# A change to a kernel

A Trainium2 kernel in Tile. Each change is traced through the code before it is run; then its result is given, and at the end why.

## The reference

~~~python
import numpy as np
def setup_inputs():
    batch, seq, dim = 16, 512, 1024
    num_loras = 8
    return {
        "x": np.random.randn(batch, seq, dim).astype(np.float32),
        "router_weights": np.random.randn(dim, num_loras).astype(np.float32),
    }
def reference(x: np.ndarray, router_weights: np.ndarray) -> np.ndarray:
    logits = np.matmul(x, router_weights)
    exp_logits = np.exp(logits - np.max(logits, axis=-1, keepdims=True))
    return (exp_logits / np.sum(exp_logits, axis=-1, keepdims=True)).astype(np.float32)
import numpy as _np_drawn
_drawn = setup_inputs
def setup_inputs():
    _np_drawn.random.seed(160462276)
    return _drawn()
~~~

## The kernel

This version passes the check below.

~~~python
from contextlib import ExitStack
import concourse.bass as bass
import concourse.tile as tile
from concourse import bass_utils, mybir
from concourse.masks import make_identity
from concourse._compat import with_exitstack
@with_exitstack
def kernel_body(
    ctx: ExitStack,
    tc: tile.TileContext,
    x: bass.AP,
    router_weights: bass.AP,
    out: bass.AP,
):
    nc = tc.nc
    P = 128
    B, S, D = x.shape
    D2, N = router_weights.shape
    assert D2 == D
    M = B * S
    fp32 = mybir.dt.float32
    bf16 = mybir.dt.bfloat16
    Exp = mybir.ActivationFunctionType.Exp
    X = mybir.AxisListType.X
    ALU = mybir.AluOpType
    Q, L, T = 4, 32, 4
    G = M // (T * P)
    GB = 4
    NB = G // GB
    W = D // 2
    WB = W // L
    KO = D // P
    TAIL_T = T - 1
    assert G * T * P == M and NB * GB == G
    x_v = x.rearrange("b s d -> (b s) d").rearrange("(t p g) d -> t p g d", t=T, p=P)
    out_v = out.rearrange("b s n -> (b s) n").rearrange(
        "(t q l g) n -> t l q g n", t=T, q=Q, l=L
    )
    out_tail = out.rearrange("b s n -> (b s) n").rearrange("(t p g) n -> t p g n", t=T, p=P)
    const = ctx.enter_context(tc.tile_pool(name="const", bufs=1))
    xpool = ctx.enter_context(tc.tile_pool(name="x", bufs=9))
    xtail = ctx.enter_context(tc.tile_pool(name="xtail", bufs=1))
    tpool = ctx.enter_context(tc.tile_pool(name="xt", bufs=2))
    xtp = ctx.enter_context(tc.tile_pool(name="xT", bufs=2))
    sm = ctx.enter_context(tc.tile_pool(name="sm", bufs=2))
    ps_lt = ctx.enter_context(tc.tile_pool(name="ps_lt", bufs=2, space=bass.MemoryType.PSUM))
    ps_out = ctx.enter_context(tc.tile_pool(name="ps_out", bufs=2, space=bass.MemoryType.PSUM))
    ps_t = ctx.enter_context(tc.tile_pool(name="ps_t", bufs=2, space=bass.MemoryType.PSUM))
    ps_lg = ctx.enter_context(tc.tile_pool(name="ps_lg", bufs=1, space=bass.MemoryType.PSUM))
    LAST = NB - 1
    TAIL_LOADS = [2, 1, 1]
    with tc.manual_schedule():
        xs = {}
        tail = []
        ident_bf = const.tile([P, P], bf16)
        ident = const.tile([P, P], fp32)
        for nb in range(NB):
            for t in range(T):
                if nb == LAST and t == TAIL_T:
                    g = nb * GB
                    for i, r in enumerate(TAIL_LOADS):
                        xb = xtail.tile([P, r, D], bf16, name=f"xl{i}", tag=f"xl{i}")
                        nc.gpsimd.dma_start(out=xb[:], in_=x_v[t, :, g:g + r, :])
                        tail += [(xb, k) for k in range(r)]
                        g += r
                    continue
                xb = xpool.tile([P, GB, D], bf16, name="xb")
                if nb == 0 and t == 0:
                    for k in range(GB):
                        nc.gpsimd.dma_start(out=xb[:, k, :], in_=x_v[t, :, k, :])
                else:
                    nc.gpsimd.dma_start(out=xb[:], in_=x_v[t, :, nb * GB:(nb + 1) * GB, :])
                xs[nb, t] = xb
                if nb == 0 and t == 0:
                    make_identity(nc, ident)
        w_blk = const.tile([P, WB, 2 * N], fp32)
        w_nat = const.tile([P, KO, N], fp32)
        wv = router_weights.rearrange("(b i two) n -> i b (two n)", i=L, two=2)
        for q in range(Q):
            nc.sync.dma_start(out=w_blk[q * L:(q + 1) * L], in_=wv)
        nc.sync.dma_start(
            out=w_nat[:], in_=router_weights.rearrange("(ko ki) n -> ki ko n", ki=P)
        )
        wd = const.tile([P, WB, 2, Q * N], bf16)
        nc.vector.memset(wd[:], 0.0)
        for q in range(Q):
            nc.vector.tensor_copy(
                out=wd[q * L:(q + 1) * L, :, :, q * N:(q + 1) * N],
                in_=w_blk[q * L:(q + 1) * L].rearrange("p b (two n) -> p b two n", two=2),
            )
        w_bf = const.tile([P, KO, N], bf16)
        nc.vector.tensor_copy(out=w_bf[:], in_=w_nat[:])
        nc.vector.tensor_copy(out=ident_bf[:], in_=ident[:])
        fold = const.tile([P, Q * N], fp32)
        nc.vector.reduce_sum(
            fold[:], ident[:].rearrange("p (c j) -> p j c", c=Q), axis=X
        )
        outv = const.tile([P, Q, G, N], fp32)
        out_t = const.tile([P, GB, N], fp32)
        def softmax(lg, rows, dst, np_):
            shape = [np_] + rows
            ax = X
            mx = sm.tile([P] + rows + [1], fp32, name="mx")
            nc.vector.reduce_max(mx[:np_, ..., 0], lg, axis=ax)
            ex = sm.tile([P] + rows + [N], fp32, name="ex")
            nc.vector.tensor_tensor(
                out=ex[:np_], in0=lg, in1=mx[:np_].broadcast_to(shape + [N]), op=ALU.subtract
            )
            ev = sm.tile([P] + rows + [N], fp32, name="ev")
            nc.scalar.activation(ev[:np_], ex[:np_], func=Exp)
            ssum = sm.tile([P] + rows + [1], fp32, name="ssum")
            nc.vector.reduce_sum(ssum[:np_, ..., 0], ev[:np_], axis=ax)
            inv = sm.tile([P] + rows + [1], fp32, name="inv")
            nc.vector.reciprocal(inv[:np_], ssum[:np_])
            nc.vector.tensor_tensor(
                out=dst, in0=ev[:np_], in1=inv[:np_].broadcast_to(shape + [N]), op=ALU.mult
            )
        xts = {}
        def turn(nb, t):
            if t == 0:
                xts[nb] = tpool.tile([P, T, GB, W], fp32, name="xt")
            nc.vector.transpose(
                out=xts[nb][:, t].rearrange("p g w -> p (g w)"),
                in_=xs[nb, t][:].rearrange("p g d -> p (g d)").bitcast(fp32),
            )
        def logits(nb, nt):
            lt = ps_lt.tile([P, T, GB, L], fp32, name="lt")
            xv = xts[nb][:].rearrange("p t g w -> p (t g w)").bitcast(bf16).rearrange(
                "p (t g b l two) -> p t g b l two", t=T, g=GB, b=WB, two=2
            )
            steps = 2 * WB
            for s in range(steps):
                b, two = divmod(s, 2)
                c = s % Q
                nc.tensor.matmul(
                    lt[c * L:(c + 1) * L, 0:nt],
                    lhsT=wd[:, b, two, :],
                    rhs=xv[:, 0:nt, :, b, :, two],
                    start=(s < Q),
                    stop=(s >= steps - Q),
                )
            return lt
        def back(nb, nt, lt):
            lts = sm.tile([P, GB, T, L], fp32, name="lts")
            nc.scalar.copy(lts[:, :, 0:nt, :].rearrange("p g t l -> p t g l"), lt[:, 0:nt])
            po = ps_out.tile([P, GB, Q, N], fp32, name="po")
            for g in range(GB):
                nc.tensor.matmul(
                    po[0:nt * L, g].rearrange("p q n -> p (q n)"),
                    lhsT=lts[:, g, 0:nt, :],
                    rhs=fold[:],
                    start=True,
                    stop=True,
                )
            softmax(
                po[0:nt * L],
                [GB, Q],
                outv[0:nt * L, :, nb * GB:(nb + 1) * GB, :].rearrange("p q g n -> p g q n"),
                nt * L,
            )
        def store(g0, g1, t, eng):
            eng.dma_start(
                out=out_v[t, :, :, g0:g1, :], in_=outv[t * L:(t + 1) * L, :, g0:g1, :]
            )
        lt = {}
        for nb in range(NB):
            nt = T if nb < LAST else TAIL_T
            for t in range(nt):
                turn(nb, t)
                if t == 1 and nb > 0:
                    back(nb - 1, T, lt.pop(nb - 1))
            lt[nb] = logits(nb, nt)
        for t in range(T):
            store(0, LAST * GB, t, nc.sync)
        lg = ps_lg.tile([P, GB, N], fp32, name="lg")
        def project(j, xT):
            for ko in range(KO):
                nc.tensor.matmul(
                    lg[:, j, :], lhsT=xT[:, ko, :], rhs=w_bf[:, ko, :],
                    start=(ko == 0), stop=(ko == KO - 1),
                )
        pend = None
        for j, (xb, k) in enumerate(tail):
            pt = ps_t.tile([P, KO, P], bf16, name="pt")
            for ko in range(KO):
                nc.tensor.transpose(pt[:, ko, :], xb[:, k, ko * P:(ko + 1) * P], ident_bf[:])
            xT = xtp.tile([P, KO, P], bf16, name="xT")
            nc.vector.tensor_copy(out=xT[:], in_=pt[:])
            if pend is not None:
                project(*pend)
            if j == 0:
                back(LAST, TAIL_T, lt.pop(LAST))
                for t in range(TAIL_T):
                    store(LAST * GB, G, t, nc.sync)
            pend = (j, xT)
        project(*pend)
        softmax(lg[:], [GB], out_t[:], P)
        nc.scalar.dma_start(out=out_tail[TAIL_T, :, LAST * GB:G, :], in_=out_t[:])
_INS = ['x', 'router_weights']
_OUTS = [((16, 512, 8), 'float32')]
def kernel(**inputs):
    import numpy as _np
    import concourse.bacc as _bacc
    import concourse.tile as _tile
    from concourse import mybir as _mybir
    from concourse.bass_utils import run_bass_kernel_spmd as _run
    nc = _bacc.Bacc("TRN2", target_bir_lowering=False, num_devices=1)
    arrays, args = {}, []
    for name in _INS:
        a = _np.ascontiguousarray(inputs[name])
        if a.dtype.kind in "iu":
            a = a.astype(_np.int64)
        arrays[f"in_{name}_dram"] = a
        args.append(nc.dram_tensor(f"in_{name}_dram", a.shape, _mybir.dt.from_np(a.dtype), kind="ExternalInput").ap())
    for i, (shape, dtype) in enumerate(_OUTS):
        dt = _mybir.dt.from_np(_np.dtype(dtype))
        args.append(nc.dram_tensor(f"out_{i}_dram", shape, dt, kind="ExternalOutput").ap())
    with _tile.TileContext(nc) as tc:
        kernel_body(tc, *args)
    r = _run(nc, [arrays], core_ids=[0])
    got = tuple(r.results[0][f"out_{i}_dram"] for i in range(len(_OUTS)))
    return got[0]
~~~

## The check

Each version is built for the chip and then run in the instruction-level simulator with its race detector on. The run must end, and the outputs must be finite and agree with the reference within bounds. A version can fail by a data race, a semaphore race, a deadlock, NaN or inf, wrong values, a read of memory that it has not written, or a refusal by the build. The simulator fills memory that was never written with NaN and refuses most reads of bytes that still belong to an earlier tile. Tile gives a tile its slot at its first write; tiles of one tag take their slots in the order in which the code first writes them, while other ready work may be reordered; a deadlock over slots is found when the kernel is built.

## Change 1, to the kernel above

~~~diff
--- before.py
+++ after.py
@@ -26,104 +26,141 @@
     Q, L, T = 4, 32, 4
     G = M // (T * P)
     GB = 4
-    NB = G // GB
+    NB = G // GB - 1
     W = D // 2
     WB = W // L
     KO = D // P
-    TAIL_T = T - 1
-    assert G * T * P == M and NB * GB == G
+    assert G * T * P == M and (NB + 1) * GB == G
     x_v = x.rearrange("b s d -> (b s) d").rearrange("(t p g) d -> t p g d", t=T, p=P)
     out_v = out.rearrange("b s n -> (b s) n").rearrange(
         "(t q l g) n -> t l q g n", t=T, q=Q, l=L
     )
-    out_tail = out.rearrange("b s n -> (b s) n").rearrange("(t p g) n -> t p g n", t=T, p=P)
+    out_tail = out.rearrange("b s n -> (b s) n").rearrange("(t p g) n -> p t g n", t=T, p=P)
+    TAIL = [(0, 0, 4), (1, 0, 2), (1, 2, 2), (2, 0, 2), (2, 2, 1), (2, 3, 1)]
+    TAIL += [(3, k, 1) for k in range(GB)]
+    blocks = [(t, k) for t in range(T) for k in range(GB)]
+    NT = len(blocks)
+    GROUPS = [8, 7, 1]
     const = ctx.enter_context(tc.tile_pool(name="const", bufs=1))
-    xpool = ctx.enter_context(tc.tile_pool(name="x", bufs=9))
-    xtail = ctx.enter_context(tc.tile_pool(name="xtail", bufs=1))
+    bpool = ctx.enter_context(tc.tile_pool(name="xb", bufs=6))
+    tail_pool = ctx.enter_context(tc.tile_pool(name="xtail", bufs=1))
     tpool = ctx.enter_context(tc.tile_pool(name="xt", bufs=2))
-    xtp = ctx.enter_context(tc.tile_pool(name="xT", bufs=2))
+    xtp = ctx.enter_context(tc.tile_pool(name="xT", bufs=4))
     sm = ctx.enter_context(tc.tile_pool(name="sm", bufs=2))
-    ps_lt = ctx.enter_context(tc.tile_pool(name="ps_lt", bufs=2, space=bass.MemoryType.PSUM))
-    ps_out = ctx.enter_context(tc.tile_pool(name="ps_out", bufs=2, space=bass.MemoryType.PSUM))
-    ps_t = ctx.enter_context(tc.tile_pool(name="ps_t", bufs=2, space=bass.MemoryType.PSUM))
-    ps_lg = ctx.enter_context(tc.tile_pool(name="ps_lg", bufs=1, space=bass.MemoryType.PSUM))
-    LAST = NB - 1
-    TAIL_LOADS = [2, 1, 1]
+    ps_lt = ctx.enter_context(tc.tile_pool(name="ps_lt", bufs=1, space=bass.MemoryType.PSUM))
+    ps_out = ctx.enter_context(tc.tile_pool(name="ps_out", bufs=1, space=bass.MemoryType.PSUM))
+    ps_t = ctx.enter_context(tc.tile_pool(name="ps_t", bufs=3, space=bass.MemoryType.PSUM))
+    ps_lg = ctx.enter_context(tc.tile_pool(name="ps_lg", bufs=2, space=bass.MemoryType.PSUM))
+    ps_f = ctx.enter_context(tc.tile_pool(name="ps_f", bufs=1, space=bass.MemoryType.PSUM))
     with tc.manual_schedule():
-        xs = {}
-        tail = []
+        xf = const.tile([P, GB, D], fp32)
+        nc.sync.dma_start(out=xf[:], in_=x_v[0, :, 0:GB, :])
+        w16 = const.tile([WB, L, 2 * N], fp32)
+        w8 = const.tile([KO, P, N], fp32)
+        nc.scalar.dma_start(
+            out=w8[:], in_=router_weights.rearrange("(ko ki) n -> ko ki n", ko=KO)
+        )
+        nc.scalar.dma_start(
+            out=w16[:], in_=router_weights.rearrange("(b i two) n -> b i (two n)", b=WB, two=2)
+        )
+        ident = const.tile([P, P], fp32)
         ident_bf = const.tile([P, P], bf16)
-        ident = const.tile([P, P], fp32)
+        filler = const.tile([P, 512], bf16)
+        wd = const.tile([P, WB, 2, Q * N], bf16)
+        xbs = {(0, 0): bpool.tile([P, GB, D], bf16, name="xb")}
+        nc.scalar.copy(xbs[0, 0][:], xf[:])
+        n_sw = 0
         for nb in range(NB):
             for t in range(T):
-                if nb == LAST and t == TAIL_T:
-                    g = nb * GB
-                    for i, r in enumerate(TAIL_LOADS):
-                        xb = xtail.tile([P, r, D], bf16, name=f"xl{i}", tag=f"xl{i}")
-                        nc.gpsimd.dma_start(out=xb[:], in_=x_v[t, :, g:g + r, :])
-                        tail += [(xb, k) for k in range(r)]
-                        g += r
+                if (nb, t) == (0, 0):
                     continue
-                xb = xpool.tile([P, GB, D], bf16, name="xb")
-                if nb == 0 and t == 0:
-                    for k in range(GB):
-                        nc.gpsimd.dma_start(out=xb[:, k, :], in_=x_v[t, :, k, :])
-                else:
-                    nc.gpsimd.dma_start(out=xb[:], in_=x_v[t, :, nb * GB:(nb + 1) * GB, :])
-                xs[nb, t] = xb
-                if nb == 0 and t == 0:
+                xb = bpool.tile([P, GB, D], bf16, name="xb")
+                nc.gpsimd.dma_start(out=xb[:], in_=x_v[t, :, nb * GB:(nb + 1) * GB, :])
+                xbs[nb, t] = xb
+                n_sw += 1
+                if n_sw == 2:
                     make_identity(nc, ident)
-        w_blk = const.tile([P, WB, 2 * N], fp32)
-        w_nat = const.tile([P, KO, N], fp32)
-        wv = router_weights.rearrange("(b i two) n -> i b (two n)", i=L, two=2)
+                    nc.gpsimd.memset(wd[:], 0.0)
+                    nc.gpsimd.memset(filler[:], 0.5)
+        tail = {}
+        for i, (t, k0, r) in enumerate(TAIL):
+            xb = tail_pool.tile([P, r, D], bf16, name=f"xl{i}", tag=f"xl{i}")
+            g = NB * GB + k0
+            nc.gpsimd.dma_start(out=xb[:], in_=x_v[t, :, g:g + r, :])
+            for k in range(r):
+                tail[t, k0 + k] = xb[:, k, :]
+        nc.vector.tensor_copy(out=ident_bf[:], in_=ident[:])
+        lg = ps_lg.tile([P, 8, N], fp32, name="lg")
+        for n in range(N):
+            nc.tensor.transpose(lg[:, n, :], w8[:, :, n], ident[0:KO, 0:KO])
+        w_bf = const.tile([P, KO, N], bf16)
+        nc.vector.tensor_copy(out=w_bf[:], in_=lg[:].rearrange("p n ko -> p ko n"))
+        w16q = const.tile([WB, Q, L, 2 * N], fp32)
         for q in range(Q):
-            nc.sync.dma_start(out=w_blk[q * L:(q + 1) * L], in_=wv)
-        nc.sync.dma_start(
-            out=w_nat[:], in_=router_weights.rearrange("(ko ki) n -> ki ko n", ki=P)
+            nc.vector.tensor_copy(out=w16q[:, q], in_=w16[:])
+        lt = ps_lt.tile([P, T, GB, L], fp32, name="lt")
+        wt = lt[:].rearrange("p t g l -> p (t g l)")[:, 0:2 * N * WB].rearrange(
+            "p (two n b) -> p two n b", two=2, n=N
         )
-        wd = const.tile([P, WB, 2, Q * N], bf16)
-        nc.vector.memset(wd[:], 0.0)
+        for two in range(2):
+            for n in range(N):
+                nc.tensor.transpose(
+                    wt[:, two, n, :],
+                    w16q[:, :, :, two * N + n].rearrange("b q i -> b (q i)"),
+                    ident[0:WB, 0:WB],
+                )
         for q in range(Q):
-            nc.vector.tensor_copy(
-                out=wd[q * L:(q + 1) * L, :, :, q * N:(q + 1) * N],
-                in_=w_blk[q * L:(q + 1) * L].rearrange("p b (two n) -> p b two n", two=2),
-            )
-        w_bf = const.tile([P, KO, N], bf16)
-        nc.vector.tensor_copy(out=w_bf[:], in_=w_nat[:])
-        nc.vector.tensor_copy(out=ident_bf[:], in_=ident[:])
+            for two in range(2):
+                nc.vector.tensor_copy(
+                    out=wd[q * L:(q + 1) * L, :, two, q * N:(q + 1) * N],
+                    in_=wt[q * L:(q + 1) * L, two].rearrange("p n b -> p b n"),
+                )
         fold = const.tile([P, Q * N], fp32)
         nc.vector.reduce_sum(
             fold[:], ident[:].rearrange("p (c j) -> p j c", c=Q), axis=X
         )
-        outv = const.tile([P, Q, G, N], fp32)
-        out_t = const.tile([P, GB, N], fp32)
-        def softmax(lg, rows, dst, np_):
-            shape = [np_] + rows
-            ax = X
+        outv = const.tile([P, Q, NB * GB, N], fp32)
+        out_t = const.tile([P, T, GB, N], fp32)
+        spare = ps_f.tile([P, 512], fp32)
+        def fill(n):
+            for _ in range(n):
+                nc.tensor.matmul(
+                    spare[:], lhsT=filler[:, 0:P], rhs=filler[:], start=True, stop=True
+                )
+        def softmax_steps(lg, rows, dst, last=None):
             mx = sm.tile([P] + rows + [1], fp32, name="mx")
-            nc.vector.reduce_max(mx[:np_, ..., 0], lg, axis=ax)
             ex = sm.tile([P] + rows + [N], fp32, name="ex")
-            nc.vector.tensor_tensor(
-                out=ex[:np_], in0=lg, in1=mx[:np_].broadcast_to(shape + [N]), op=ALU.subtract
-            )
             ev = sm.tile([P] + rows + [N], fp32, name="ev")
-            nc.scalar.activation(ev[:np_], ex[:np_], func=Exp)
             ssum = sm.tile([P] + rows + [1], fp32, name="ssum")
-            nc.vector.reduce_sum(ssum[:np_, ..., 0], ev[:np_], axis=ax)
             inv = sm.tile([P] + rows + [1], fp32, name="inv")
-            nc.vector.reciprocal(inv[:np_], ssum[:np_])
-            nc.vector.tensor_tensor(
-                out=dst, in0=ev[:np_], in1=inv[:np_].broadcast_to(shape + [N]), op=ALU.mult
-            )
+            shape = [P] + rows + [N]
+            def peak():
+                nc.vector.reduce_max(mx[..., 0], lg, axis=X)
+            def power():
+                nc.vector.tensor_tensor(
+                    out=ex[:], in0=lg, in1=mx[:].broadcast_to(shape), op=ALU.subtract
+                )
+                nc.scalar.activation(ev[:], ex[:], func=Exp)
+            def total():
+                nc.vector.reduce_sum(ssum[..., 0], ev[:], axis=X)
+            def recip():
+                nc.vector.reciprocal(inv[:], ssum[:])
+            def scale():
+                nc.vector.tensor_tensor(
+                    out=dst, in0=ev[:], in1=inv[:].broadcast_to(shape), op=ALU.mult
+                )
+                if last is not None:
+                    last()
+            return [peak, power, total, recip, scale]
         xts = {}
         def turn(nb, t):
             if t == 0:
                 xts[nb] = tpool.tile([P, T, GB, W], fp32, name="xt")
             nc.vector.transpose(
                 out=xts[nb][:, t].rearrange("p g w -> p (g w)"),
-                in_=xs[nb, t][:].rearrange("p g d -> p (g d)").bitcast(fp32),
+                in_=xbs[nb, t][:].rearrange("p g d -> p (g d)").bitcast(fp32),
             )
-        def logits(nb, nt):
+        def logits(nb):
             lt = ps_lt.tile([P, T, GB, L], fp32, name="lt")
             xv = xts[nb][:].rearrange("p t g w -> p (t g w)").bitcast(bf16).rearrange(
                 "p (t g b l two) -> p t g b l two", t=T, g=GB, b=WB, two=2
@@ -133,69 +170,128 @@
                 b, two = divmod(s, 2)
                 c = s % Q
                 nc.tensor.matmul(
-                    lt[c * L:(c + 1) * L, 0:nt],
+                    lt[c * L:(c + 1) * L],
                     lhsT=wd[:, b, two, :],
-                    rhs=xv[:, 0:nt, :, b, :, two],
+                    rhs=xv[:, :, :, b, :, two],
                     start=(s < Q),
                     stop=(s >= steps - Q),
                 )
             return lt
-        def back(nb, nt, lt):
+        def copy_out(lt):
             lts = sm.tile([P, GB, T, L], fp32, name="lts")
-            nc.scalar.copy(lts[:, :, 0:nt, :].rearrange("p g t l -> p t g l"), lt[:, 0:nt])
+            nc.scalar.copy(lts[:].rearrange("p g t l -> p t g l"), lt[:])
+            return lts
+        def back(nb, lts):
             po = ps_out.tile([P, GB, Q, N], fp32, name="po")
             for g in range(GB):
                 nc.tensor.matmul(
-                    po[0:nt * L, g].rearrange("p q n -> p (q n)"),
-                    lhsT=lts[:, g, 0:nt, :],
+                    po[:, g].rearrange("p q n -> p (q n)"),
+                    lhsT=lts[:, g],
                     rhs=fold[:],
                     start=True,
                     stop=True,
                 )
-            softmax(
-                po[0:nt * L],
-                [GB, Q],
-                outv[0:nt * L, :, nb * GB:(nb + 1) * GB, :].rearrange("p q g n -> p g q n"),
-                nt * L,
+            def stored():
+                if nb == NB - 1:
+                    for t in range(T):
+                        nc.sync.dma_start(
+                            out=out_v[t, :, :, 0:NB * GB, :], in_=outv[t * L:(t + 1) * L]
+                        )
+            return softmax_steps(
+                po[:], [GB, Q],
+                outv[:, :, nb * GB:(nb + 1) * GB, :].rearrange("p q g n -> p g q n"), stored,
             )
-        def store(g0, g1, t, eng):
-            eng.dma_start(
-                out=out_v[t, :, :, g0:g1, :], in_=outv[t * L:(t + 1) * L, :, g0:g1, :]
+        lt = None
+        later = []
+        for nb in range(NB):
+            for t in range(T):
+                turn(nb, t)
+                if lt is not None:
+                    if t == 0:
+                        later = back(nb - 1, copy_out(lt))
+                    else:
+                        for _ in range(2):
+                            if later:
+                                later.pop(0)()
+            lt = logits(nb)
+        first = [sum(GROUPS[:i]) for i in range(len(GROUPS))]
+        group_of = {a + i: (gr, i) for gr, a in enumerate(first) for i in range(GROUPS[gr])}
+        lgs = {}
+        late = {}
+        def project(j, xT, kos=range(KO)):
+            gr, i = group_of[j]
+            if gr not in lgs:
+                lgs[gr] = ps_lg.tile([P, 8, N], fp32, name="lg")
+            for ko in kos:
+                nc.tensor.matmul(
+                    lgs[gr][:, i, :], lhsT=xT[:, ko, :], rhs=w_bf[:, ko, :],
+                    start=(ko == 0), stop=(ko == KO - 1),
+                )
+            return gr if i == GROUPS[gr] - 1 else None
+        def rows_of(gr):
+            flat = out_t[:].rearrange("p t g n -> p (t g) n")
+            return flat[:, first[gr]:first[gr] + GROUPS[gr], :]
+        def store_tail(t0, t1):
+            nc.sync.dma_start(
+                out=out_tail[:, t0:t1, NB * GB:G, :].rearrange("p t g n -> p t (g n)"),
+                in_=out_t[:, t0:t1].rearrange("p t g n -> p t (g n)"),
             )
-        lt = {}
-        for nb in range(NB):
-            nt = T if nb < LAST else TAIL_T
-            for t in range(nt):
-                turn(nb, t)
-                if t == 1 and nb > 0:
-                    back(nb - 1, T, lt.pop(nb - 1))
-            lt[nb] = logits(nb, nt)
-        for t in range(T):
-            store(0, LAST * GB, t, nc.sync)
-        lg = ps_lg.tile([P, GB, N], fp32, name="lg")
-        def project(j, xT):
+        def done(gr):
+            stored = (lambda: store_tail(0, 2)) if gr == 0 else None
+            later.extend(softmax_steps(lgs[gr][:, 0:GROUPS[gr], :], [GROUPS[gr]], rows_of(gr), stored))
+        pend = []
+        def project_next():
+            gr = project(*pend.pop(0))
+            if gr is not None:
+                done(gr)
+        lts = copy_out(lt)
+        for j, tk in enumerate(blocks):
+            xb = tail[tk]
+            pt = ps_t.tile([P, KO, P], bf16, name="pt")
+            xT = xtp.tile([P, KO, P], bf16, name="xT")
+            if j == NT - 1:
+                while pend:
+                    project_next()
+                for step in later[:2]:
+                    step()
+                del later[:2]
+                H = KO // 2
+                for h in range(2):
+                    for ko in range(h * H, (h + 1) * H):
+                        nc.tensor.transpose(pt[:, ko, :], xb[:, ko * P:(ko + 1) * P], ident_bf[:])
+                    nc.vector.tensor_copy(
+                        out=xT[:, h * H:(h + 1) * H, :], in_=pt[:, h * H:(h + 1) * H, :]
+                    )
+                for h in range(2):
+                    project(j, xT, range(h * H, (h + 1) * H))
+                break
             for ko in range(KO):
-                nc.tensor.matmul(
-                    lg[:, j, :], lhsT=xT[:, ko, :], rhs=w_bf[:, ko, :],
-                    start=(ko == 0), stop=(ko == KO - 1),
-                )
-        pend = None
-        for j, (xb, k) in enumerate(tail):
-            pt = ps_t.tile([P, KO, P], bf16, name="pt")
-            for ko in range(KO):
-                nc.tensor.transpose(pt[:, ko, :], xb[:, k, ko * P:(ko + 1) * P], ident_bf[:])
-            xT = xtp.tile([P, KO, P], bf16, name="xT")
+                nc.tensor.transpose(pt[:, ko, :], xb[:, ko * P:(ko + 1) * P], ident_bf[:])
             nc.vector.tensor_copy(out=xT[:], in_=pt[:])
-            if pend is not None:
-                project(*pend)
-            if j == 0:
-                back(LAST, TAIL_T, lt.pop(LAST))
-                for t in range(TAIL_T):
-                    store(LAST * GB, G, t, nc.sync)
-            pend = (j, xT)
-        project(*pend)
-        softmax(lg[:], [GB], out_t[:], P)
-        nc.scalar.dma_start(out=out_tail[TAIL_T, :, LAST * GB:G, :], in_=out_t[:])
+            if later:
+                later.pop(0)()
+            pend.append((j, xT))
+            if len(pend) > 2:
+                project_next()
+            if j == 1:
+                later = back(NB - 1, lts) + later
+            if j < NT - 2:
+                fill(2)
+        for step in later[:2]:
+            step()
+        del later[:2]
+        gr = len(GROUPS) - 1
+        lg1 = lgs[gr][:, 0, :]
+        low = sm.tile([P, 1], fp32, name="low")
+        nc.vector.reduce_max(low[:], lg1, axis=X, negate=True)
+        ev1 = sm.tile([P, N], fp32, name="ev1")
+        s1 = sm.tile([P, 1], fp32, name="s1")
+        nc.scalar.activation(ev1[:], lg1, func=Exp, bias=low[:], accum_out=s1[:])
+        for step in later:
+            step()
+        nc.vector.reciprocal(s1[:], s1[:])
+        nc.vector.tensor_scalar_mul(rows_of(gr)[:, 0, :], ev1[:], s1[:])
+        store_tail(2, 4)
 _INS = ['x', 'router_weights']
 _OUTS = [((16, 512, 8), 'float32')]
 def kernel(**inputs):
~~~

### Trace

1. Hunks in order.
   - Sizes: `NB` becomes 16//4 − 1 = 3. `TAIL_T` goes. `out_tail` becomes `p t g n`. `TAIL`, `blocks` (16) and `GROUPS = [8, 7, 1]` appear.
   - Pools: `xb` has 6 slots, `xT` 4. PSUM has `ps_lt` 1, `ps_out` 1, `ps_t` 3, `ps_lg` 2, `ps_f` 1.
   - Loads: the first x block goes through fp32 `xf` and a ScalarE copy. The weights arrive as `w8` and `w16` on the scalar queue. `wd` and `filler` are set on GpSimd.
   - Weights: PE transposes go through `lg`, then `w_bf`; from `w16q` they go through `lt`, then `wd`.
   - `softmax` becomes a list of steps; `fill` writes `spare`.
   - `logits`, `copy_out` and `back` are full width; steps are popped between turns.
   - Tail: 16 blocks, three logit groups, the last block in halves, a short softmax and two tail stores.

2. PSUM space. `lt` is 4·4·32·4 = 2048 B, `po` 512 fp32, `pt` 8·128·2 = 2048 B, `spare` 512 fp32, and `lg` pads to a bank. The banks are 1+1+3+2+1 = 8, exactly the eight available.

3. SBUF bytes per partition. `const`: 16384 (`xf`) + 2048 + 4096 + 512 + 256 + 1024 + 2048 + 128 + 8192 (`w16q`) + 128 + 1536 + 512 = 36864. `xb` is 6·8192 = 49152, the tail 16 rows·2048 = 32768, `xt` 65536, `xT` 8192, `sm` about 6.6 KB. The sum is about 199100 against roughly 212992 usable, so more than 13 KB remains.

4. Are the transposed weights the same values? `w8[ko, ki, n]` holds row ko·128+ki. `nc.tensor.transpose(lg[:, n, :], w8[:, :, n], ident[0:KO, 0:KO])` takes [8,128] to [128,8]. `lg[:, n, :]` has 8 columns, and KO = N = 8, so the shape fits. The read `p n ko -> p ko n` yields the former `w_bf`. Output and input are both fp32.

5. `w16[b, i, two*N+n]` holds row 64b+2i+two. `w16q` repeats it over q; q has stride 512 and i stride 16, with 32·16 = 512, so `b (q i)` merges into 128 columns. `wt` occupies 2·8·16 = 256 of 512 columns. Partition q·32+i then holds w[64b+2i+two, n], and the copies to `wd[q*L:(q+1)*L, :, two, q*N:(q+1)*N]` have shape [32,16,8] on both sides and stay on their partitions. Several transposes share a bank; each may clear written-bits, but the Trainium skill's PSUM page says a clear leaves data alone and a transpose needs no sum. All `wd` bytes have a writer: `nc.gpsimd.memset(wd[:], 0.0)` first, the diagonal copies after. It is SBUF, so GpSimd is legal there.

6. Could GpSimd block ahead of the identity? `make_identity` and both memsets follow the second DMA, when three `xb` slots are used. The seventh `xb` waits for `turn(0, 0)`, which needs `xbs[0, 0]`, written by ScalarE from `xf`, and earlier VectorE work needing `ident`, `w8` and `w16`. None of that sits behind the seventh DMA. In general tile j needs turn j−6, and that turn needs only loads up to j−6. The tail loads come last and have their own tags. No cycle.

7. Single-slot `lt`: the weight view is last read by the `wd` copies before `logits(0)`. `logits(1)` is preceded by `copy_out(lt)` at nb=1, t=0; the same at nb=2. `turn(2, 0)` reuses the slot of `xts[0]` after `logits(0)`. The starts `s < Q` cover the four quadrants, one per c.

8. Step lists. At nb=1, `back(0, ...)` gives five steps; t=1 and t=2 pop two each, t=3 the fifth. Same at nb=2. `po` with one slot is read by peak and power only, both issued before the next `back`. `stored` fires only for block 2, after the last `scale`, so all 12 columns of `outv` are written before its DMAs.

9. Tail by hand. j=0 and j=1 fill `pend`; `back(2, lts)` comes at j=1. j=2: peak and project 0; j=6: scale plus stores. j=9: project 7 ends group 0, five steps join `later`. j=10: peak, then project 8 opens group 1. j=14: scale of group 0 and `store_tail(0, 2)`, project 12, with `pend` = [13, 14]. j=15: both are projected, `done(1)` adds five steps, peak and power run, then the last block. Afterwards total and recip, later scale. Every step runs once. `later` is rebound, but `done` reads it through the enclosing scope, so it extends the current list.

10. `ps_lg` slots: weight `lg`, group 0, then group 1 in the first slot after the `w_bf` copy. Group 2 needs group 0's slot, whose last reader is `power` at j=11. `xT` for block j needs project j−4; projects through j−3 are issued by then. `pt` copies precede its reuse.

11. Does the halved last block collide? PE transposes of half 1 and VectorE's read of half 0 are in the same `pt` bank. The Trainium skill makes any such overlap an error even at disjoint columns. Both accesses go through the one tile `pt`, and Tile's bank-level dependency tracking serialises two engines on a bank within a tensor; no manual critical section bypasses it. The cost is time only. The halves of `project` keep `start` at ko=0 and `stop` at ko=7, with nothing else opening a group in that bank between.

12. `spare` is written only by PE from `filler`, which is set throughout; it is never read. Its bank is its own.

13. Last softmax: `low` is −max, and exp(x+low) with `accum_out=s1` gives the sum along the row in fp32. ScalarE may read PSUM and take a [128,1] bias. VectorE's reduction of that bank comes before it through `low`. The reciprocal is in place on `s1`, then the [P,1] scalar multiplies `ev1`.

14. Store addresses: row t·2048 + p·16 + g, equal to `x_v`. Flat j = 4t+g, so group 0 is t=0..1 and groups 1 and 2 are t=2..3. `store_tail(2, 4)` follows both scale steps. `outv` covers g 0..11 and the tail 12..15, so all rows are written once.

15. Weighing: no fault was followed to a failure. The riskiest new access is `in_=pt[:, h * H:(h + 1) * H, :]` while the other half is transposed; the single `pt = ps_t.tile(...)` closes it through bank dependencies. The reuse of `lt` for weights is closed by the `wd` copies. The forecast is a pass, with residual doubt over builder acceptance of the strided fp32 transposes.

Verdict before the run: it passes the check (chance of passing: 86 in 100).

### Result

The version passed the check. It also gave the right result on a Trainium2 chip.

## Why change 1 passed

A near version deadlocked:

~~~text
DeadlockException: Deadlock detected!
Tile xb_119 (needed by I-120, InstDMACopy from kernel.py::77) is waiting for a slot of tag 'xb' (without tag= or offset=, a tile's tag is its name) of pool 'xb' (bufs=6); all of that tag's slots are held by xb_101, xb_103, xb_111, xb_113, xb_115, xb_117.
If the tiles on a line above must be live at the same time, raise bufs= for their tag or give some of them another tag.
  line 315, in kernel: with _tile.TileContext(nc) as tc:
~~~

From that version to this one:

~~~diff
--- before.py
+++ after.py
@@ -69,4 +69,5 @@
         wd = const.tile([P, WB, 2, Q * N], bf16)
         xbs = {(0, 0): bpool.tile([P, GB, D], bf16, name="xb")}
+        nc.scalar.copy(xbs[0, 0][:], xf[:])
         n_sw = 0
         for nb in range(NB):
@@ -89,5 +90,4 @@
             for k in range(r):
                 tail[t, k0 + k] = xb[:, k, :]
-        nc.scalar.copy(xbs[0, 0][:], xf[:])
         nc.vector.tensor_copy(out=ident_bf[:], in_=ident[:])
         lg = ps_lg.tile([P, 8, N], fp32, name="lg")
@@ -290,7 +290,6 @@
         for step in later:
             step()
-        nc.vector.tensor_scalar(
-            out=rows_of(gr)[:, 0, :], in0=ev1[:], scalar1=s1[:], scalar2=None, op0=ALU.divide
-        )
+        nc.vector.reciprocal(s1[:], s1[:])
+        nc.vector.tensor_scalar_mul(rows_of(gr)[:, 0, :], ev1[:], s1[:])
         store_tail(2, 4)
 _INS = ['x', 'router_weights']
~~~

The place most easily broken is the first write of `xbs[0, 0]`. Tag `xb` has six slots for NB·T = 12 tiles, and a tile takes its slot at its first write, in code order (a rule stated with the check). Here `nc.scalar.copy(xbs[0, 0][:], xf[:])` stands before the load loop, so this tile is first. The seventh `xb` then waits only for `turn(0, 0)`, whose inputs do not depend on that seventh load.

In the near version the same copy stood after every load, so `xbs[0, 0]` was twelfth in line. The first six loads filled the slots; the message lists six holders and `xb_119` as the next waiting. Its holders are likely (0,1) to (1,2): the step in numbering from `xb_103` to `xb_111` fits the identity and memset work after the second load.

Those slots free only after their turns, which under `tc.manual_schedule()` likely follow `turn(0, 0)` on VectorE. That turn needs the copy, the copy needs a slot, and no slot frees. Tile finds this while building, so that version gave no program for a chip. The earlier passing kernel was protected because a DMA wrote its (0,0) tile first.

The trace in hindsight. The forecast was right. Step 6 decided it: with `xbs[0, 0]` counted first, three slots are in use after the second load and tile j needs turn j−6. That count holds only because the copy precedes the loop, a line the step neither quotes nor places; it says just "written by ScalarE from `xf`". Step 15 ranks the halved `pt` bank as riskiest, while the near run shows the slot order was the fragile place.

Recounted: eight PSUM banks, 36864 B of constants, about 199100 B in all, the step lists through j=15, and the `lg` slots. Step 2 is false on one size: `po` is 4·4·8 = 128 fp32, which is 512 B, not 512 fp32; it is still padded to one bank, so the count of eight stands.

The result settles the doubt over the strided fp32 transposes: the build accepted them, and the chip gave the right result.

To carry over. When a tile's first write changes from a load to a compute copy, find that copy's place among the first writes of its tag, and check that the tile consumed first gets a slot before later loads fill them all.
